# State-space layer, multi-head latent attention and final RMS norm over 2048 tokens

A Trainium2 kernel in Tile, and a series of changes to it. Each change is traced through the code, then its result is given.

The kernel runs a state-space (Mamba) layer, then latent attention with 16 heads over 2048 tokens, and last an output projection with a final norm. In `heads`, each job is a head and a block of 512 queries: `maxima` finds the causal row maxima in PSUM and sends them, negated, through `m_d` into rows 96:98 of the query tile, and `scores` then takes two key blocks per step, with keys on partitions. ScalarE writes the exponential to `x` and its F16 high half to `u[:, 0]` of a `PTs` tile, and VectorE or GpSimd writes the remainder to `u[:, 1]`. `values` multiplies both halves by the value tile a few steps later, when the `held` list is longer than `HELD`. TensorE instructions keep the order of the code under `manual_schedule`, and Tile derives the waits between engines from the reads and writes that the code traces.

## The inputs

The reference program's inputs, by name, type and shape:

~~~text
x: float32 [1, 2048, 1024]
positions: int32 [1, 2048]
g_pre: float32 [2, 1024]
ssm_w_in: float32 [1, 1024, 5152]
ssm_conv_w: float32 [1, 4, 3072]
ssm_conv_b: float32 [1, 3072]
ssm_dt_bias: float32 [1, 32]
ssm_A_log: float32 [1, 32]
ssm_D: float32 [1, 32]
ssm_g_out: float32 [1, 2048]
ssm_w_out: float32 [1, 2048, 1024]
kv_g_in: float32 [1024]
kv_w_down: float32 [1024, 288]
kv_g_latent: float32 [256]
kv_w_up: float32 [256, 2048]
mla_w_in: float32 [1, 1024, 1408]
mla_g_q: float32 [1, 384]
mla_w_uq: float32 [1, 384, 1536]
mla_w_out: float32 [1, 1024, 1024]
g_final: float32 [1024]
~~~

## The kernel

This version passes the check below. Parts that the changes do not touch are left out, as marked.

~~~python
from contextlib import ExitStack, nullcontext
from itertools import zip_longest
import numpy as np
import concourse.bass as bass
import concourse.tile as tile
from concourse import mybir
from concourse._compat import with_exitstack
F32 = mybir.dt.float32
F32R = mybir.dt.float32r
BF16 = mybir.dt.bfloat16
F16 = mybir.dt.float16
I32 = mybir.dt.int32
AF = mybir.ActivationFunctionType
ALU = mybir.AluOpType
AX = mybir.AxisListType
PSUM = bass.MemoryType.PSUM
DRAM = bass.MemoryType.DRAM
P = 128
T = 2048
D = 1024
DI = 2048
G = 4
H = 32
NH = 16
EPS = 1e-6
TB = 512
NB = T // TB
KD = D // P
NEG = -1.0e30
WRAW = 5
WSP = 5
AHEAD = 10
UPS = (0, 1, 2, 3, 6, 4, 5)
SZ = 4
EV0 = ['big', 'Xp', 'big', 'Sp', 'wsp']
EV1 = ['big', 'yT', 'Xp', 'big', 'Sp']
HELD = 3
READY = 6
ROOM = 1600, 500, 250
TURN = 3
MSCALE = 64.0
LN16 = 2.772588722239781
MAGIC = 12582912.0
XSCALE = 1024.0
CSCALE = 2048.0
TINY = 2.0 ** -100
TWO_PI = 6.283185307179586
PI_LO = 3.1415925
INV = [
    1.0, 0.5623413324356079, 0.3162277638912201, 0.17782793939113617,
    0.10000000149011612, 0.05623413249850273, 0.03162277489900589, 0.017782794311642647,
    0.009999999776482582, 0.005623413249850273, 0.003162277629598975, 0.0017782794311642647,
    0.0010000000474974513, 0.000562341301701963, 0.0003162277571391314, 0.00017782794020604342,
]
PACKED = (("ident", P), ("triu", P), ("mask", P), ("g0", KD), ("go", 16), ("cw", 96), ("cb", 24),
          ("g1", KD), ("gk", KD), ("gkl", 2), ("gqs", 3), ("inv", 1),
          ("dtb", H), ("ea", H), ("Dsk", H))
PACK = sum(n for _, n in PACKED)
C1, C2, C3 = 6.28125, 1.93500518798828125e-3, 3.01991598196e-7
class Net:
    def __init__(self, tc, a):
        self.tc, self.nc, self.a = tc, tc.nc, a
        self.n = 0
        self.late = ["y", "Xd", "st0", "st1", "y", "Xd", "st2", "st3"]
    def name(self, s):
        self.n += 1
        return f"{s}_{self.n}"
    def t(self, pool, tag, shape, dt=F32, bufs=None):
        return pool.tile(shape, dt, name=self.name(tag), tag=tag, bufs=bufs)
    def mm3(self, out, l_hi, l_lo, r_hi, r_lo, start, stop):
        mm = self.nc.tensor.matmul
        mm(out, l_hi, r_hi, start=start, stop=False)
        mm(out, l_hi, r_lo, start=False, stop=False)
        mm(out, l_lo, r_hi, start=False, stop=stop)
    def sweep(self, nk, banks, weights, product, evacuate):
        ni, w = len(banks), {}
        order = [(k, i) for i in range(ni) for k in (0, 1)]
        order += [(k, i) for k in range(2, nk - 2) for i in range(ni)]
        order += [(k, i) for i in range(ni) for k in (nk - 2, nk - 1)]
        for n, (k, i) in enumerate(order):
            if k not in w:
                w[k] = weights(k)
            product(banks[i], k, i, w[k], k == 0, k == nk - 1)
# ... lines 84 to 87 left out
    def split(self, hi, lo, src, scale=None):
        nc = self.nc
        if scale is None:
            nc.scalar.activation(hi, src, AF.Copy)
            nc.vector.tensor_tensor(lo, src, hi.bitcast(F32), ALU.subtract)
        else:
            nc.scalar.activation(hi, src, AF.Copy, scale=scale)
            nc.vector.scalar_tensor_tensor(lo, src, scale, hi.bitcast(F32), ALU.mult, ALU.subtract)
    def pair16(self, hi, lo, src, scale=1.0):
        self.nc.scalar.activation(hi, src, AF.Copy, scale=scale)
        self.nc.vector.scalar_tensor_tensor(lo, src, scale, hi, ALU.mult, ALU.subtract)
    def kept(self, d, k, made, last):
        if k not in made:
            with self.tc.high_priority(AHEAD):
                c = min(2, last - k)
                u = self.t(self.wp, "wsp", [P, c, 2, d.shape[3]], F16, bufs=WSP)
                self.nc.sync.dma_start(u, d[k:k + c].rearrange("k p s c -> p k s c"))
            for j in range(c):
                made[k + j] = u[:, j, 0], u[:, j, 1]
        return made[k]
    def kept_late(self, d):
        with self.tc.high_priority(AHEAD):
            tag = self.late[0]
            self.late = self.late[1:] + self.late[:1]
            u = self.t(self.sp, tag, [P, 2, TB], F16, bufs=1 if tag[:2] == "st" else 2)
            self.nc.sync.dma_start(u, d)
        return u[:, 0], u[:, 1]
    def powers(self, ss, n, up, down):
        v = self.nc.vector
        ps = self.t(self.pp, "tr", [P, TB], bufs=4)
        self.nc.tensor.matmul(ps[:, :n], self.ones, ss, start=True, stop=True)
        x = self.t(self.sm, "pwx", [P, 4])[:, :n]
        v.tensor_scalar(x, ps[:, :n], 1e-30, None, ALU.max)
        e, f = (self.t(self.sm, f"pw{i}", [P, 4], I32)[:, :n] for i in range(2))
        v.tensor_scalar(e, x.bitcast(I32), 23, None, ALU.logical_shift_right)
# ... lines 123 to 128 left out
    def w_in(self, kind, g, k):
        w = self.a["ssm_w_in"][k * P:(k + 1) * P]
        if kind == 0:
            return w[:, DI + DI:DI + DI + 1024].rearrange("p (n q c) -> p n q c", n=2, q=G)[:, :, g, :]
        c0 = (2 - kind) * DI + g * 512
        return w[:, c0:c0 + 512]
    def scan(self, g, kinds, place, hold=False, early=0):
        nc = self.nc
        ss = self.t(self.sm, "ss", [P, 3, 4], bufs=2)
        todo = [(kind, i, 4 if kind == 0 else 2) for kind in kinds for i in range(2 if kind == 0 else 4)]
        def fetch(kind, i, per):
            x, n = place(kind), D // per
            for j in range(per):
                d = x[:, j * n:(j + 1) * n]
                nc.sync.dma_start(d.rearrange("p (n c) -> p n c", n=2) if kind == 0 else d,
                                  self.w_in(kind, g, per * i + j))
                if hold:
                    self.held[kind, g, per * i + j] = d
            return x
        ready = []
        for m, (kind, i, per) in enumerate(todo):
            while len(ready) < min(m + 1 + early, len(todo)):
                ready.append(fetch(*todo[len(ready)]))
            junk = self.t(self.sp, "yt", [P, D], BF16, bufs=2)
            nc.scalar.activation(junk, ready[m], AF.Square, accum_out=ss[:, kind, i:i + 1])
            if i == KD // per - 1:
                if kind == 0:
                    nc.vector.tensor_tensor(ss[:, 0, 0:1], ss[:, 0, 0:1], ss[:, 0, 1:2], ALU.add)
                else:
                    nc.vector.tensor_reduce(ss[:, kind, 0:1], ss[:, kind, :], AX.X, ALU.add)
            yield
        lo, hi = kinds[0], kinds[-1] + 1
# ... lines 161 to 165 left out
    def settle(self):
        for d, u in self.owed:
            self.nc.sync.dma_start(d, u)
        self.owed = []
    def wpair(self, b, kind, g, k, w):
        if k in w:
            return w.pop(k)
        nc, n = self.nc, 256 if kind == 0 else 512
        with self.tc.high_priority(AHEAD):
            u = self.t(self.wp, "wsp", [P, 2, 2, n], F16, bufs=WSP)
            d = self.wi_d[kind][g, k // 2]
            if b == 0:
                raws = []
                for j in range(2):
                    raw = self.held.pop((kind, g, k + j), None)
                    if raw is None:
                        raw = self.t(self.wp, "wraw", [P, TB], bufs=WRAW)[:, :n]
                        nc.sync.dma_start(raw.rearrange("p (n c) -> p n c", n=2) if kind == 0 else raw,
# ... lines 184 to 194 left out
    def rsqrt(self, pool, ms, n):
# ... lines 196 to 210 left out
        return y
    def rows_rms(self, tiles, junk, width):
        nc = self.nc
        ms = self.t(self.sm, "ms", [P, 4])
        for i, (x, j) in enumerate(zip(tiles, junk)):
            nc.scalar.activation(j, x, AF.Square, scale=float(width) ** -0.5,
                                 accum_out=ms[:, i:i + 1])
        return self.rsqrt(self.sm, ms[:, :len(tiles)], len(tiles))
    def transposed(self, tiles, k, tag="tr"):
        ps = self.t(self.pp, tag, [P, TB], bufs=4)
        for i, x in enumerate(tiles):
            self.nc.tensor.transpose(ps[:, i * P:(i + 1) * P], x[:, k * P:(k + 1) * P], self.ident)
        return ps
    def constants(self, cp):
        nc, a = self.nc, self.a
        self.pack = cp.tile([P, PACK], F32, name="pack")
        self.idb = cp.tile([P, P], BF16, name="idb")
        self.mk = cp.tile([P, P], BF16, name="mk")
        at = 0
        for name, n in PACKED:
            setattr(self, name, self.pack[:, at:at + n])
            at += n
    def layer_constants(self, cp):
# ... lines 234 to 238 left out
        self.ones_r = cp.tile([P, P], F32R, name="ones")
        self.ones = self.ones_r.bitcast(F32)
        nc.vector.memset(self.ones, 1.0)
        self.halo = cp.tile([P, 24, 3], F32, name="halo")
        nc.vector.memset(self.halo, 0.0)
        self.halfpi = cp.tile([P, 1], F32, name="halfpi")
        nc.vector.memset(self.halfpi, TWO_PI / 4)
        self.wdt = cp.tile([P, KD, 2, H], F16, name="wdt")
        self.up, self.down = (cp.tile([P, G, 3], F32, name=n) for n in ("up", "down"))
        self.half = cp.tile([P, G], F32, name="half")
        self.xdown = cp.tile([P, 1], F32, name="xdown")
        self.gou, self.wod = (cp.tile([P, n], F32, name=m) for m, n in (("gou", 16), ("wod", G)))
        self.ku = cp.tile([P, 1], F32, name="ku")
        self.gains = cp.tile([P, 2 * KD + 2 + 3 + 2], F32, name="gains")
# ... lines 253 to 256 left out
        self.mdown = cp.tile([P, 5], F32, name="mdown")
        self.kdown, self.qdown, self.ddown, self.gdown, self.ghalf = (self.mdown[:, i:i + 1] for i in range(5))
        self.dtdown = cp.tile([P, 1], F32, name="dtdown")
# ... lines 260 to 275 left out
    def layers(self):
        with ExitStack() as ctx:
            tc = self.tc
            early = ExitStack()
            self.hh = early.enter_context(tc.tile_pool(name="hh", bufs=8, side="right"))
            self.wp = ctx.enter_context(tc.tile_pool(name="wp", bufs=4))
            self.sp = ctx.enter_context(tc.tile_pool(name="sp", bufs=2))
            cp = ctx.enter_context(tc.tile_pool(name="fc", bufs=1))
            self.fd = ctx.enter_context(tc.tile_pool(name="fd", bufs=2, space=DRAM))
            self.mamba(cp)
            self.mla(early)
    def mamba(self, cp):
# ... lines 288 to 296 left out
        first += [self.t(self.sp, "yT", [P, D], bufs=4) for _ in range(4)]
        def later(kind):
            return self.t(self.hh, "hx", [P, D], bufs=4)
        def together(*parts):
            for group in zip_longest(*parts):
                yield
        def beneath(part, *others):
            for _ in part:
                for other in others:
                    next(other, None)
                yield
        def behind(part, n):
            for _ in range(n):
                yield
            yield from part
# ... lines 312 to 318 left out
        def thinned(part, n):
            for m, _ in enumerate(part):
                yield
                if m % n == n - 1:
                    yield
# ... lines 324 to 364 left out
    def second_weights(self):
# ... lines 366 to 368 left out
        def make(todo):
            raws = []
            for m, (src, gain, d) in enumerate(todo):
# ... lines 372 to 381 left out
                yield
        def rows(w, k, c0, n):
            return w[k * P:(k + 1) * P, c0:c0 + n]
        w_in = a["mla_w_in"]
# ... lines 386 to 435 left out
    def second_powers(self):
        nc, v, a = self.nc, self.nc.vector, self.a
        ss, first = self.t(self.sm, "hs", [P, 53], bufs=1), (0, 4, 13, 21, 45)
        def rows(w, k, c0, n):
            return w[k * P:(k + 1) * P, c0:c0 + n]
        pieces = [(rows(a["kv_w_up"], k, c * TB, TB), self.gkl[:, k:k + 1], ((0, 0, TB),))
# ... lines 442 to 505 left out
    def prep(self, b, gain=None, tag="tr", each=4):
        xs = self.xn.pop(b)
        self.xT[b] = []
        for k in range(KD):
            ps = self.transposed(xs, k, tag)
            u = self.t(self.xq, "xT", [P, 2, TB], F16, bufs=8)
            self.pair16(u[:, 0, :], u[:, 1, :], ps, XSCALE if gain is None else gain[:, k:k + 1])
            self.xT[b].append(u)
            if k % each == each - 1:
                yield
# ... lines 516 to 520 left out
            def weights(k):
                return self.wpair(b, kind, g, k, made)
            def product(bank, k, i, w, start, stop):
                s = slice(i * P, (i + 1) * P)
                self.mm3(bank, w[0][:, s], w[1][:, s], xT[k][:, 0, :], xT[k][:, 1, :], start, stop)
# ... lines 526 to 545 left out
        def weights(k):
            return self.wpair(b, 2, g, k, made)
        def product(bank, k, i, w, start, stop):
            s = slice(i * P, (i + 1) * P)
            self.mm3(bank, xT[k][:, 0, s], xT[k][:, 1, s], *w, start, stop)
        def evacuate(bank, i):
            sz = self.t(self.sp, "sz", [P, TB], bufs=SZ)
            nc.scalar.activation(sz, bank, AF.Tanh, scale=self.half[:, g:g + 1])
            nc.vector.scalar_tensor_tensor(sz, sz, 1.0, bank, ALU.add, ALU.mult)
            out.append(sz)
        yield from self.sweep(KD, banks, weights, product, evacuate)
        self.sz[b, g] = out
    def rows_out(self, g, n, j):
        r0 = g * 512 + j * P
        return self.a["ssm_w_out"][r0:r0 + P, n * TB:(n + 1) * TB]
    def out_power(self, g):
# ... lines 562 to 576 left out
        yield
    def w_out(self, b, g, n, j, made):
        if j in made:
            return made.pop(j)
# ... lines 581 to 613 left out
            def weights(j):
                return self.w_out(b, g, n, j, made)
            def product(bank, j, i, w, start, stop):
                self.mm3(bank, yT[i][:, 0, j, :], yT[i][:, 1, j, :], *w, start, stop)
            def evacuate(bank, i):
                hv = hs[i][:, n * 512:(n + 1) * 512]
                nc.vector.scalar_tensor_tensor(hv, bank, rr[:, i:i + 1], hv, ALU.mult, ALU.add)
# ... lines 621 to 624 left out
    def steps(self, b):
# ... lines 626 to 640 left out
        def tmp(tag):
            return self.t(self.sp, tag, [P, P])
        def b4(x):
            return x.unsqueeze(1).to_broadcast([P, 4, H])
        def v4(x):
            return x.rearrange("p (c h) -> p c h", c=4)
# ... lines 647 to 674 left out
        d = self.fd.tile([P, P], F32, name=self.name("cumT"), tag="cumT")
# ... lines 676 to 678 left out
    def ssd(self, b, g):
# ... lines 680 to 685 left out
        def v8(x):
            return x.rearrange("p (h d) -> p h d", h=8)
        def pair(tag, n, bufs):
            return self.t(self.sp, tag, [P, 2, n], F32R, bufs=bufs)
        def halves(u, x):
            act(u[:, 0], x, AF.Copy)
            nc.gpsimd.tensor_tensor(u[:, 1], x, u[:, 0].bitcast(F32), ALU.subtract)
            return u
        def turn(y):
            ps = self.t(self.pp, "tr", [P, TB], bufs=4)
            for j in range(4):
                nc.tensor.transpose(ps[:, j * P:(j + 1) * P], y[:, j * P:(j + 1) * P], self.ident)
            u = self.t(self.sp, "yT", [P, 2, 4, P], F16 if b else F32R, bufs=4)
            (self.pair16 if b else self.split)(u[:, 0], u[:, 1], ps.rearrange("p (j t) -> p j t", j=4))
            self.yT[b, g].append(u)
# ... lines 701 to 703 left out
        for c in range(4):
            s = slice(c * P, (c + 1) * P)
            h0 = c * H + g * 8
            def heads(x):
                return x[:, h0:h0 + 8].unsqueeze(2).to_broadcast([P, 8, 64])
            first = b == 0 and c == 0
            last = b == NB - 1 and c == 3
            def between():
                pi = self.t(self.pp, "tr", [P, TB], bufs=4)
                self.mm3(pi, Ct[:, 0], Ct[:, 1], old[:, 0], old[:, 1], True, True)
                t = self.t(self.sp, "yt", [P, TB], bufs=2)
                v.tensor_tensor(v8(t), v8(pi), heads(ecum), ALU.mult)
                return t
            E = self.t(self.sp, "big", [P, D], bufs=2).rearrange("p (h t) -> p h t", h=8)
# ... lines 718 to 726 left out
            CB = self.t(self.sp, "CB", [P, P], bufs=2)
# ... lines 728 to 802 left out
    def ev(self, dt=F32R):
        self.evs = self.evs[1:] + self.evs[:1]
        tag = self.evs[0]
        if tag == "wsp":
            return self.t(self.wp, tag, [P, 2, TB], dt, bufs=WSP)
        bufs = {"big": 2, "yT": 4}.get(tag, 1)
        return self.t(self.sp, tag, [P, 2, TB], dt, bufs=bufs)
    def mla(self, early):
        def go(part, n=99):
            for _ in range(n):
                if next(part, self) is self:
                    break
# ... lines 815 to 870 left out
    def rope(self, p1, p2, cos, sin, d1, d2, n, t0, scale=1.0):
        nc, v = self.nc, self.nc.vector
        for pa, fa, pb, fb, op, d in ((p1, cos, p2, sin, ALU.subtract, d1), (p1, sin, p2, cos, ALU.add, d2)):
            x = self.t(self.sp, "cacc", [P, TB], bufs=2)
            y = self.t(self.sp, "craw", [P, TB], bufs=3)
            v.tensor_tensor(x[:n], pa[:n], fa[:n], ALU.mult)
            v.tensor_tensor(y[:n], pb[:n], fb[:n], ALU.mult)
            v.tensor_tensor(x[:n], x[:n], y[:n], op)
            u = self.ev(F16)
            self.pair16(u[:n, 0, :], u[:n, 1, :], x[:n], scale)
            nc.gpsimd.dma_start(d[:, :, t0:t0 + TB], u[:n])
    def token_gemm(self, xT, w, width, tag):
        banks = [self.t(self.pp, tag, [P, TB], bufs=4) for _ in range(4)]
        for k in range(KD):
            u = w(k)
            for i in range(4):
                s = slice(i * P, (i + 1) * P)
                self.mm3(banks[i][:, :width], xT[k][:, 0, s], xT[k][:, 1, s],
                         u[0][:, :width], u[1][:, :width], k == 0, k == KD - 1)
        return banks
    def latent(self, banks, width, total, down):
        nc = self.nc
        raw = [self.t(self.sp, "xs", [P, TB], bufs=8) for _ in range(4)]
        for i in range(4):
            nc.scalar.activation(raw[i][:, :total], banks[i][:, :total], AF.Copy, scale=down)
        nrm = [x[:, :width] for x in raw]
        r = self.rows_rms(nrm, [self.t(self.sp, "yt", [P, D], BF16, bufs=2)[:, :width] for _ in raw], width)
        for i in range(4):
            nc.vector.tensor_scalar(nrm[i], nrm[i], r[:, i:i + 1], None, ALU.mult)
        return nrm, raw
    def turned(self, nrm, scale, tag):
        out = []
        for k in range(nrm[0].shape[1] // P):
            ps = self.transposed(nrm, k)
            u = self.t(self.sp, tag, [P, 2, TB], F16, bufs=4)
            self.pair16(u[:, 0], u[:, 1], ps, scale)
            out.append((u[:, 0], u[:, 1]))
        return out
    def mla_kv_down(self, b, tables):
        nc, made = self.nc, {}
        banks = self.token_gemm(self.xT[NB + b], lambda k: self.kept(self.wd_d, k, made, KD), 288, "mm")
        nrm, raw = self.latent(banks, 256, 288, self.ddown)
        yield
        self.cT = self.turned(nrm, CSCALE, "BC")
        pk = []
        for j in range(2):
            ps = self.t(self.pp, "tr", [P, TB], bufs=4)
            for i in range(4):
                nc.tensor.transpose(ps[0:16, i * P:(i + 1) * P], raw[i][:, 256 + 16 * j:272 + 16 * j], self.ident)
            pk.append(ps)
        self.rope(pk[0], pk[1], *tables, self.kr_d[0:16], self.kr_d[16:32], 16, b * TB, self.ku[:16])
    def mla_cq(self, b):
        made = {}
        banks = self.token_gemm(self.xT[NB + b], lambda k: self.kept(self.wq_d, k, made, KD), 384, "tr")
        nrm, _ = self.latent(banks, 384, 384, self.gdown)
        yield
        self.qT += self.turned(nrm, XSCALE, "yT")
    def mla_gate(self, b, n):
        nc, v, xT, t0, made = self.nc, self.nc.vector, self.xT[NB + b], b * TB, {}
        banks = [self.t(self.pp, "mm" if n == 0 else "tr", [P, TB], bufs=4) for _ in range(4)]
        def weights(k):
            return self.kept_late(self.wg_d[n][k]) if b + n else self.kept(self.wg_d[n], k, made, KD)
        def product(bank, k, i, w, start, stop):
            s = slice(i * P, (i + 1) * P)
            self.mm3(bank, w[0][:, s], w[1][:, s], xT[k][:, 0, :], xT[k][:, 1, :], start, stop)
        def evacuate(bank, i):
            sz = self.t(self.sp, "xs", [P, TB], bufs=8)
            nc.scalar.activation(sz, bank, AF.Tanh, scale=self.ghalf)
            v.scalar_tensor_tensor(sz, sz, 1.0, bank, ALU.add, ALU.mult)
            r0 = n * 512 + i * P
            (nc.sync if b == NB - 1 else nc.gpsimd).dma_start(self.gate_d[r0:r0 + P, t0:t0 + TB], sz)
        yield from self.sweep(KD, banks, weights, product, evacuate)
    def mla_up(self, b, tables):
        nc, cT, t0 = self.nc, self.cT, b * TB
        def bank(tag):
            return self.t(self.pp, tag, [P, TB], bufs=4)
        def chan(xT, u, i, tag):
            ps, s = bank(tag), slice(i * P, (i + 1) * P)
            for k, x in enumerate(xT):
                self.mm3(ps, u[k][0][:, s], u[k][1][:, s], x[0], x[1], k == 0, k == len(xT) - 1)
            return ps
        def out(ps, d, scale):
            u = self.ev(F16)
            self.pair16(u[:, 0, :], u[:, 1, :], ps, scale)
            nc.gpsimd.dma_start(d[:, :, t0:t0 + TB], u)
        def groups():
            for n in UPS:
                made, nk = {}, 2 if n < 4 else 3
                yield n, [self.kept(self.wu_d[n], k, made, nk) for k in range(nk)]
        todo = groups()
        ahead = next(todo)
        while ahead:
            (n, w), ahead = ahead, next(todo, None)
            qT = self.qT
            for i in range(2 if n == 6 else 4):
# ... lines 966 to 968 left out
                elif n < 4:
# ... lines 970 to 974 left out
                    self.pair16(uv[:, :, 1, :], uv[:, :, 0, :], ps.rearrange("p (h d) -> p h d", h=8), 2.0 ** -15)
                    c0 = (n - 2) * 1024
                    nc.gpsimd.dma_start(self.v_d[t0 + i * P:t0 + (i + 1) * P, c0:c0 + 1024], u)
                elif n < 6:
                    out(chan(qT, w, i, "mm"), self.qn_d[r0:r0 + P], self.qdown)
                else:
                    self.rope(chan(qT, w, i, "mm"), chan(qT, w, i + 2, "mm"), *tables, self.q1_d[i * P:(i + 1) * P],
                              self.q2_d[i * P:(i + 1) * P], P, t0, self.qdown)
                yield
    def open_heads(self):
        nc = self.nc
        self.tail = ExitStack()
        self.hp = self.tail.enter_context(
            self.tc.tile_pool(name="hp", bufs=2, side="right", reuse_waits="tile"))
# ... lines 989 to 992 left out
        for i in range(2):
            nc.gpsimd.memset(self.keys[i][96:98, 0, :], MSCALE)
            nc.gpsimd.memset(self.vals[i][:, :, 128:130], 2.0 ** -14)
        self.load_k(0, 0, NB - 1)
    def load_vq(self):
        self.load_k(0, NB - 1, NB)
        self.load_q(0, 0)
        self.load_v(0)
        self.load_q(0, 1)
    def load_k(self, h, lo, hi):
        nc, ts, K = self.nc, slice(lo * TB, hi * TB), self.keys[h % 2]
        nc.sync.dma_start(K[0:64, :, ts], self.kn_d[h * 64:(h + 1) * 64, :, ts])
        nc.sync.dma_start(K[64:96, :, ts], self.kr_d[:, :, ts])
    def load_v(self, h):
        V = self.vals[h % 2]
        self.nc.sync.dma_start(V[:, :, 0:128], self.v_d[:, h * P:(h + 1) * P].rearrange("(k p) d -> p k d", p=P))
    def load_q(self, h, n):
        nc, ts = self.nc, slice(n * TB, (n + 1) * TB)
        Q = self.quer[h, n] = self.t(self.xq, "xT", [98, 2, TB], F16, bufs=8)
        nc.sync.dma_start(Q[0:64], self.qn_d[h * 64:(h + 1) * 64, :, ts])
        nc.sync.dma_start(Q[64:80], self.q1_d[h * 16:(h + 1) * 16, :, ts])
        nc.sync.dma_start(Q[80:96], self.q2_d[h * 16:(h + 1) * 16, :, ts])
    def load_wo(self, k):
        raw = self.t(self.wo, "wr", [P, 2, TB], bufs=4)
        self.nc.sync.dma_start(raw.rearrange("p n c -> p (n c)"), self.a["mla_w_out"][k * P:(k + 1) * P, :])
        self.wraw.append(raw)
    def attention(self):
        with ExitStack() as ctx:
            self.wo = self.tail.enter_context(self.tc.tile_pool(name="wo", bufs=1, side="right", reuse_waits="tile"))
            self.wraw = []
            sp = ctx.enter_context(self.tc.tile_pool(name="asp", bufs=2, reuse_waits="tile"))
            self.ap = ctx.enter_context(self.tc.tile_pool(name="ap", bufs=2, space=PSUM, reuse_waits="tile"))
            with self.tc.manual_schedule(engines={mybir.EngineType.PE}):
                self.heads(sp)
    def heads(self, sp):
        nc, v, act, mm = self.nc, self.nc.vector, self.nc.scalar.activation, self.nc.tensor.matmul
        keys, vals, quer = self.keys, self.vals, self.quer
        turned = [self.t(sp, f"nm{i}", [P, 32], F16, bufs=1) for i in range(3)]
        ln16 = self.t(sp, "ln16", [P, 1], bufs=1)
        nc.gpsimd.memset(ln16, LN16)
        for u in turned:
            nc.gpsimd.memset(u, 0.0)
        fence = self.t(sp, "fence", [P, 2 * TB + P], BF16, bufs=1)
        nc.gpsimd.memset(fence[:, :2 * TB], 0.0)
        nc.gpsimd.tensor_copy(fence[:, 2 * TB:], self.mk)
        def cuts(kv):
            first = kv if kv <= 2 * TB else TB if kv <= 3 * TB else 2 * TB
            return [(0, first)] + ([(first, kv - first)] if kv > first else [])
        jobs = [(h, qb) for h in range(NH) for qb in range(NB)]
        chunks, ends, cols = [], [], [0]
        for n, (h, qb) in enumerate(jobs):
            for j in range(4):
                parts = cuts(qb * TB + (j + 1) * P)
                for i, (c0, w) in enumerate(parts):
                    chunks.append((n, j, i, c0, w, i == len(parts) - 1))
                    cols.append(cols[-1] + w + P)
            ends.append(len(chunks))
        duos = [(n, kb) for n, (h, qb) in enumerate(jobs) for kb in range(0, 4 * qb + 4, 2)]
        due = [cols[ends[duos[min(i + (READY if i > 8 else 3), len(duos) - 1)][0]]] for i in range(len(duos))]
        for i in range(len(duos) - 2, -1, -1):
            n, kb = duos[i + 1]
            left = kb - 4 * jobs[n][1]
            due[i] = max(due[i], due[i + 1] - (ROOM[0] if left < 0 else ROOM[1 + left // 2]))
        peak, outs, pairs = {}, {}, {}
        def bank():
            return self.t(self.ap, "s", [P, 2, TB], bufs=3)
        def maxima(n, j, i, c0, w, last):
            h, qb = jobs[n]
            if (j, i) == (0, 0):
                peak[n] = self.t(sp, "mx", [P, 2, 4], bufs=4)
                if n + 2 < len(jobs):
                    self.load_q(*jobs[n + 2])
            Q, K, qs = quer[h, qb], keys[h % 2], slice(j * P, (j + 1) * P)
            s = bank().rearrange("p a b -> p (a b)")
            for at in range(0, w, TB):
                c = min(TB, w - at)
                mm(s[:, at:at + c], Q[0:96, 0, qs], K[0:96, 0, c0 + at:c0 + at + c], start=True, stop=True)
            at = 2 * TB + P - w if last else 0
            junk = self.t(sp, "junk", [P, 2 * TB], BF16, bufs=1)
            v.tensor_tensor_reduce(junk[:, :w], s[:, :w], fence[:, at:at + w], -1.0 / MSCALE,
                                   peak[n][:, i - 1, j:j + 1] if i else 3.0e38, ALU.add, ALU.min,
                                   accum_out=peak[n][:, i, j:j + 1])
            if last and j == 3:
                e = peak.pop(n)[:, i]
                u = turned[n % 3]
                act(u[:, 0:4], e, AF.Copy)
                nc.gpsimd.tensor_tensor(u[:, 4:8], e, u[:, 0:4], ALU.subtract)
                r = self.t(sp, "rT", [P, 32], F16, bufs=2)
                v.transpose(r, u)
                nc.sync.dma_start(self.m_d[n], r)
                rows = self.m_d[n].rearrange("(g r) q -> r g q", r=32)
                for k in range(2):
                    nc.sync.dma_start(quer[h, qb][96 + k:97 + k, 0, :].rearrange("p (j g q) -> p j g q", j=4, q=32),
                                      rows[4 * k:4 * k + 4].unsqueeze(0))
        def scores(n, kb):
            h, qb = jobs[n]
            Q, K, s = quer[h, qb], keys[h % 2], bank()
            ja, jb = max(kb - 4 * qb, 0), max(kb + 1 - 4 * qb, 0)
            at, end = ja * P, 2 * TB - jb * P
            for b, j in enumerate((ja, jb)):
                ks, c = slice((kb + b) * P, (kb + b + 1) * P), slice(j * P, TB)
                o = s[:, 1, 0:TB - j * P] if b else s[:, 0, c]
                mm(o, K[0:98, 0, ks], Q[0:98, 0, c], start=True, stop=False)
                mm(o, K[0:96, 0, ks], Q[0:96, 1, c], start=False, stop=False)
                mm(o, K[0:96, 1, ks], Q[0:96, 0, c], start=False, stop=kb < 4 * qb)
                if kb >= 4 * qb:
                    mm(o[:, 0:P], self.mk, self.idb, start=False, stop=True)
            s = s.rearrange("p a b -> p (a b)")[:, at:end]
            x = self.t(sp, "x", [P, 2 * TB], bufs=3)
            act(x[:, at:end], s, AF.Exp, bias=ln16)
            u = self.t(sp, "PTs", [P, 2, 2 * TB], F16, bufs=HELD + 2)
            act(u[:, 0, at:end], x[:, at:end], AF.Copy)
            if kb < 4 * qb:
                lows(u, x, at, end, nc.gpsimd)
            else:
                fresh.append((u, x, at, end, v))
            return u
        def lows(u, x, at, end, engine):
            cut = [at, TB, end] if engine is nc.gpsimd else [at, end]
            for a, b in zip(cut, cut[1:]):
                engine.tensor_tensor(u[:, 1, a:b], x[:, a:b], u[:, 0, a:b], ALU.subtract)
        def values(n, kb, u):
            h, qb = jobs[n]
            V = vals[h % 2]
            if kb == 0:
                outs[n] = self.t(self.ap, "o", [P, 4, P], bufs=2)
            for b in range(2):
                k = kb + b
                jj = max(k - 4 * qb, 0)
                for j in range(jj, 4):
                    o = outs[n][:, j]
                    at = TB + (j - jj) * P if b else j * P
                    hi, lo = u[:, 0, at:at + P], u[:, 1, at:at + P]
                    mm(o[:, 0:64], hi, V[:, k, 0:64], start=k == 0 and j == 0, stop=False, skip_group_check=True)
                    mm(o[:, 0:65], hi, V[:, k, 64:129], start=False, stop=False, skip_group_check=True)
                    mm(o[:, 0:65], lo, V[:, k, 64:129], start=False, stop=k == 4 * qb + j, skip_group_check=True)
            if kb == 4 * qb + 2:
                finish(n)
            if kb == 4 * NB - 2 and h + 2 < NH:
                self.load_k(h + 2, 0, NB)
                self.load_v(h + 2)
        def finish(n):
            h, qb = jobs[n]
            O = outs.pop(n)
            ri = self.t(sp, "ri", [P, 4], bufs=2)
            v.reciprocal(ri, O[:, :, 64])
            if (h // 2, qb) not in pairs:
                pairs[h // 2, qb] = self.t(sp, "Op", [P, 4, 2, 64], bufs=6)
            v.tensor_tensor(pairs[h // 2, qb][:, :, h % 2, :], O[:, :, 0:64],
                            ri.unsqueeze(2).to_broadcast([P, 4, 64]), ALU.mult)
            if h % 2:
                later.append((step[0] + TURN, lambda: store(h, qb)))
        def store(h, qb):
            op = pairs.pop((h // 2, qb))
            ps = bank()[:, 0]
            for j in range(4):
                nc.tensor.transpose(ps[:, j * P:(j + 1) * P], op[:, j].rearrange("p h d -> p (h d)"), self.ident)
            o = self.t(sp, "Os", [P, TB], bufs=2)
            act(o, ps, AF.Copy)
            r0 = (h // 2) * P
            done = nc.sync.dma_start(self.o_d[r0:r0 + P, qb * TB:(qb + 1) * TB], o)
            if h == NH - 3:
                with self.tc.issue_after(done.ins):
                    self.load_wo(qb)
        step, later, held, fresh, made = [0], [], [], [], 0
        self.load_k(1, 0, NB)
        self.load_v(1)
        def waiting():
            for at, f in list(later):
                if at <= step[0]:
                    later.remove((at, f))
                    f()
        for i, (n, kb) in enumerate(duos):
            step[0] = i
            while cols[made] < due[i]:
                maxima(*chunks[made])
                made += 1
            waiting()
            if fresh:
                lows(*fresh.pop())
            held.append((n, kb, scores(n, kb)))
            if len(held) > HELD:
                values(*held.pop(0))
        lows(*fresh.pop())
        while held:
            step[0] += 1
            values(*held.pop(0))
            waiting()
        while later:
            step[0] += 1
            waiting()
    def back(self):
        nc, a, v, hp = self.nc, self.a, self.nc.vector, self.hp
        with ExitStack() as ctx:
            sp = ctx.enter_context(self.tc.tile_pool(name="bsp", bufs=2, reuse_waits="tile"))
            self.sp = sp
            us = self.t(self.sm, "us", [P, KD])
            nc.sync.dma_start(us, self.us_d.rearrange("(k p) -> p k", p=P))
            W = []
            def weights(k):
                if 2 <= k < 6:
                    W.append(self.t(self.wo, "W", [P, 2, 2, TB], F32R, bufs=4))
                elif k % 2 == 0:
                    pair = self.t(hp, f"K{k // 6}", [P, 2, 2, 2, TB], F32R, bufs=1)
                    W.extend((pair[:, 0], pair[:, 1]))
                hi, lo = W[k][:, :, 0], W[k][:, :, 1]
                nc.scalar.activation(hi, self.wraw[k], AF.Copy)
                nc.gpsimd.tensor_tensor(lo, self.wraw[k], hi.bitcast(F32), ALU.subtract)
                if k + 4 < KD:
                    self.load_wo(k + 4)
            def gated(b, k):
                early = b == 0 and k < 2
                ts, rows = slice(b * TB, (b + 1) * TB), slice(k * P, (k + 1) * P)
                if early:
# ... lines 1207 to 1217 left out
            def bank(n):
                return self.t(self.pp, ("mm", "tr")[n], [P, TB], bufs=4)
            def products(ps, u, k, i, n):
                s = slice(i * P, (i + 1) * P)
                self.mm3(ps, u[:, 0, s], u[:, 1, s], W[k][:, n, 0], W[k][:, n, 1], k == 0, k == KD - 1)
            def residual(h, ps, n):
                hv = h[:, n * 512:(n + 1) * 512]
                v.tensor_tensor(hv, hv, ps, ALU.add)
            def final(b, tiles, at):
                r = self.rows_rms(tiles, [self.t(sp, "junk", [P, D], BF16, bufs=2) for _ in tiles], D)
                for i, h in enumerate(tiles):
                    r0 = b * TB + (at + i) * P
                    v.scalar_tensor_tensor(h, h, r[:, i:i + 1], gf, ALU.mult, ALU.mult)
                    nc.sync.dma_start(a["out"][r0:r0 + P, :], h)
            def rows(b):
                hs = [self.t(sp, "h", [P, D], bufs=5) for _ in range(4)]
                for i in range(4):
                    r0 = b * TB + i * P
                    nc.sync.dma_start(hs[i], self.h_d[r0:r0 + P, :])
                return hs
            banks = {(n, i): bank(n) for n in range(2) for i in range(4)}
            for k in range(KD):
# ... lines 1240 to 1244 left out
                if k == 2:
                    gf = sp.tile([P, D], F32, name="gf")
# ... lines 1247 to 1266 left out
            for i, h in enumerate(hs):
                ms = self.t(sp, "ms", [P, 2], bufs=2)
                for n in range(2):
# ... lines 1270 to 1272 left out
                    residual(h, ps, n)
                    nc.scalar.activation(self.t(sp, "junk", [P, D], BF16, bufs=2)[:, :512], hv, AF.Square,
                                         scale=float(D) ** -0.5, accum_out=ms[:, n:n + 1])
                    if n == 0:
                        v.tensor_tensor(hv, hv, gf[:, :512], ALU.mult)
                v.tensor_tensor(ms[:, 0:1], ms[:, 0:1], ms[:, 1:2], ALU.add)
                r = self.rsqrt(self.sm, ms[:, 0:1], 1)
                lo, hi, r0 = h[:, :512], h[:, 512:], (NB - 1) * TB + i * P
                nc.scalar.activation(lo, lo, AF.Copy, scale=r)
                nc.sync.dma_start(a["out"][r0:r0 + P, :512], lo)
                v.scalar_tensor_tensor(hi, hi, r, gf[:, 512:], ALU.mult, ALU.mult)
                nc.sync.dma_start(a["out"][r0:r0 + P, 512:], hi)
    def run(self):
        tc = self.tc
        with ExitStack() as whole:
            cp = whole.enter_context(tc.tile_pool(name="const", bufs=1))
            dp = whole.enter_context(tc.tile_pool(name="dram", bufs=1, space=DRAM))
            banks = ExitStack()
            self.pp = banks.enter_context(tc.tile_pool(name="pp", bufs=4, space=PSUM, reuse_waits="tile"))
            self.sm = whole.enter_context(tc.tile_pool(name="sm", bufs=4))
            self.constants(cp)
            self.h_d = dp.tile([T, D], F32, name="h_d")
            self.gate_d = dp.tile([D, T], F32, name="gate_d")
            self.o_d = dp.tile([D, T], F32, name="o_d")
            self.m_d = dp.tile([NH * NB, P, 32], F16, name="m_d")
            self.qn_d = dp.tile([1024, 2, T], F16, name="qn_d")
            self.q1_d = dp.tile([256, 2, T], F16, name="q1_d")
            self.q2_d = dp.tile([256, 2, T], F16, name="q2_d")
            self.kn_d = dp.tile([1024, 2, T], F16, name="kn_d")
            self.kr_d = dp.tile([32, 2, T], F16, name="kr_d")
            self.v_d = dp.tile([T, 2048], F16, name="v_d")
            self.wd_d = dp.tile([KD, P, 2, 288], F16, name="wd_d")
            self.wq_d = dp.tile([KD, P, 2, 384], F16, name="wq_d")
            self.wg_d = [dp.tile([KD, P, 2, TB], F16, name=f"wg{n}_d") for n in range(2)]
            self.wu_d = [dp.tile([2 if n < 4 else 3, P, 2, TB], F16, name=f"wu{n}_d") for n in range(7)]
            self.us_d = dp.tile([1024], F32, name="us_d")
            self.wi_d = [dp.tile([G, KD // 2, P, 2, 2, n], F16, name=f"wi{i}_d") for i, n in enumerate((256, 512, 512))]
            self.wo_d = dp.tile([G, 2, 2, P, 2, 2, TB], F16, name="wo_d")
            self.xq = whole.enter_context(tc.tile_pool(name="xq", bufs=8, side="right"))
# ... lines 1312 to 1314 left out
            self.pp = banks.enter_context(tc.tile_pool(name="pe", bufs=4, space=PSUM, reuse_waits="tile"))
# ... lines 1316 to 1318 left out
def layout(x, positions, g_pre, ssm_w_in, ssm_conv_w, ssm_conv_b, ssm_dt_bias, ssm_A_log, ssm_D,
           ssm_g_out, ssm_w_out, kv_g_in, kv_w_down, kv_g_latent, kv_w_up, mla_w_in, mla_g_q,
           mla_w_uq, mla_w_out, g_final):
    def cols(v):
        return np.asarray(v).reshape(-1, P).T
    i = np.arange(P)
    up = np.asarray(kv_w_up).reshape(256, NH, 2, 64)
    uq = np.asarray(mla_w_uq)[0].reshape(384, NH, 96)
    pack = {
# ... lines 1328 to 1330 left out
        "inv": np.tile(np.array(INV, np.float32), P // 16)[:, None],
# ... lines 1332 to 1334 left out
        "dtb": np.tile(np.asarray(ssm_dt_bias), (P, 1)), "ea": np.tile(np.asarray(ssm_A_log), (P, 1)),
        "Dsk": np.tile(np.asarray(ssm_D), (P, 1)),
# ... lines 1337 to 1349 left out
def kernel(**inputs):
# ... lines 1351 to 1355 left out
    for k, v in arrays.items():
        aps[k] = nc.dram_tensor(f"in_{k}_dram", v.shape, mybir.dt.from_np(v.dtype), kind="ExternalInput").ap()
    aps["out"] = nc.dram_tensor("out_0_dram", (T, D), F32, kind="ExternalOutput").ap()
# ... lines 1359 to 1363 left out
~~~

## The check

Each version is built for the chip and then run in the instruction-level simulator with its race detector on. The run must end, and the outputs must be finite and agree with the reference within bounds. A version can fail by a data race (a PSUM bank conflict among them), a semaphore race, a deadlock, NaN or inf, wrong values, a read of memory that it has not written, or a refusal by the build. The simulator fills memory that was never written with NaN and refuses most reads of bytes that still belong to an earlier tile. Tile gives a tile its slot at its first write; tiles of one tag take their slots in the order in which the code first writes them, while other ready work may be reordered; a deadlock over slots is found when the kernel is built.

## Change 1, to the kernel above

~~~diff
--- before.py
+++ after.py
@@ -34,10 +34,9 @@
 SZ = 4
 EV0 = ['big', 'Xp', 'big', 'Sp', 'wsp']
 EV1 = ['big', 'yT', 'Xp', 'big', 'Sp']
-HELD = 3
-READY = 6
-ROOM = 1600, 500, 250
-TURN = 3
+HELD = 2
+READY = 4
+TURN = 2
 MSCALE = 64.0
 LN16 = 2.772588722239781
 MAGIC = 12582912.0
@@ -1027,14 +1026,12 @@
     def heads(self, sp):
         nc, v, act, mm = self.nc, self.nc.vector, self.nc.scalar.activation, self.nc.tensor.matmul
         keys, vals, quer = self.keys, self.vals, self.quer
-        turned = [self.t(sp, f"nm{i}", [P, 32], F16, bufs=1) for i in range(3)]
-        ln16 = self.t(sp, "ln16", [P, 1], bufs=1)
-        nc.gpsimd.memset(ln16, LN16)
+        turned = [self.t(sp, f"nm{i}", [P, 32], F16, bufs=1) for i in range(2)]
         for u in turned:
             nc.gpsimd.memset(u, 0.0)
-        fence = self.t(sp, "fence", [P, 2 * TB + P], BF16, bufs=1)
-        nc.gpsimd.memset(fence[:, :2 * TB], 0.0)
-        nc.gpsimd.tensor_copy(fence[:, 2 * TB:], self.mk)
+        fence = self.t(sp, "fence", [P, 2 * TB], BF16, bufs=1)
+        nc.gpsimd.memset(fence[:, :2 * TB - P], 0.0)
+        nc.gpsimd.tensor_copy(fence[:, 2 * TB - P:], self.mk)
         def cuts(kv):
             first = kv if kv <= 2 * TB else TB if kv <= 3 * TB else 2 * TB
             return [(0, first)] + ([(first, kv - first)] if kv > first else [])
@@ -1045,21 +1042,19 @@
                 parts = cuts(qb * TB + (j + 1) * P)
                 for i, (c0, w) in enumerate(parts):
                     chunks.append((n, j, i, c0, w, i == len(parts) - 1))
-                    cols.append(cols[-1] + w + P)
+                    cols.append(cols[-1] + w)
             ends.append(len(chunks))
         duos = [(n, kb) for n, (h, qb) in enumerate(jobs) for kb in range(0, 4 * qb + 4, 2)]
-        due = [cols[ends[duos[min(i + (READY if i > 8 else 3), len(duos) - 1)][0]]] for i in range(len(duos))]
+        due = [cols[ends[duos[min(i + READY, len(duos) - 1)][0]]] for i in range(len(duos))]
         for i in range(len(duos) - 2, -1, -1):
-            n, kb = duos[i + 1]
-            left = kb - 4 * jobs[n][1]
-            due[i] = max(due[i], due[i + 1] - (ROOM[0] if left < 0 else ROOM[1 + left // 2]))
+            due[i] = max(due[i], due[i + 1] - (3 * TB if i < 20 else 2 * TB))
         peak, outs, pairs = {}, {}, {}
         def bank():
             return self.t(self.ap, "s", [P, 2, TB], bufs=3)
         def maxima(n, j, i, c0, w, last):
             h, qb = jobs[n]
             if (j, i) == (0, 0):
-                peak[n] = self.t(sp, "mx", [P, 2, 4], bufs=4)
+                peak[n] = self.t(sp, "mx", [P, 4, 2], bufs=3)
                 if n + 2 < len(jobs):
                     self.load_q(*jobs[n + 2])
             Q, K, qs = quer[h, qb], keys[h % 2], slice(j * P, (j + 1) * P)
@@ -1067,16 +1062,24 @@
             for at in range(0, w, TB):
                 c = min(TB, w - at)
                 mm(s[:, at:at + c], Q[0:96, 0, qs], K[0:96, 0, c0 + at:c0 + at + c], start=True, stop=True)
-            at = 2 * TB + P - w if last else 0
-            junk = self.t(sp, "junk", [P, 2 * TB], BF16, bufs=1)
-            v.tensor_tensor_reduce(junk[:, :w], s[:, :w], fence[:, at:at + w], -1.0 / MSCALE,
-                                   peak[n][:, i - 1, j:j + 1] if i else 3.0e38, ALU.add, ALU.min,
-                                   accum_out=peak[n][:, i, j:j + 1])
+            if last:
+                junk = self.t(sp, "junk", [P, 2 * TB], BF16, bufs=1)
+                v.tensor_tensor_reduce(junk[:, :w], s[:, :w], fence[:, 2 * TB - w:], 1.0, -3.0e38, ALU.add, ALU.max,
+                                       accum_out=peak[n][:, j, i:i + 1])
+            else:
+                v.tensor_reduce(peak[n][:, j, i:i + 1], s[:, :w], AX.X, ALU.max)
             if last and j == 3:
-                e = peak.pop(n)[:, i]
-                u = turned[n % 3]
-                act(u[:, 0:4], e, AF.Copy)
-                nc.gpsimd.tensor_tensor(u[:, 4:8], e, u[:, 0:4], ALU.subtract)
+                m = peak.pop(n)
+                if i:
+                    x = self.t(sp, "m", [P, 4], bufs=2)
+                    v.tensor_tensor(x, m[:, :, 0], m[:, :, 1], ALU.max)
+                else:
+                    x = m[:, :, 0]
+                e = self.t(sp, "me", [P, 4], bufs=2)
+                v.tensor_scalar(e, x, -1.0 / MSCALE, LN16 / MSCALE, ALU.mult, ALU.add)
+                u = turned[n % 2]
+                v.tensor_copy(u[:, 0:4], e)
+                v.tensor_tensor(u[:, 4:8], e, u[:, 0:4], ALU.subtract)
                 r = self.t(sp, "rT", [P, 32], F16, bufs=2)
                 v.transpose(r, u)
                 nc.sync.dma_start(self.m_d[n], r)
@@ -1099,17 +1102,13 @@
                     mm(o[:, 0:P], self.mk, self.idb, start=False, stop=True)
             s = s.rearrange("p a b -> p (a b)")[:, at:end]
             x = self.t(sp, "x", [P, 2 * TB], bufs=3)
-            act(x[:, at:end], s, AF.Exp, bias=ln16)
+            act(x[:, at:end], s, AF.Exp)
             u = self.t(sp, "PTs", [P, 2, 2 * TB], F16, bufs=HELD + 2)
             act(u[:, 0, at:end], x[:, at:end], AF.Copy)
-            if kb < 4 * qb:
-                lows(u, x, at, end, nc.gpsimd)
-            else:
-                fresh.append((u, x, at, end, v))
-            return u
-        def lows(u, x, at, end, engine):
-            cut = [at, TB, end] if engine is nc.gpsimd else [at, end]
-            for a, b in zip(cut, cut[1:]):
+            return u, x, at, end
+        def lows(n, kb, u, x, at, end):
+            far = kb < 4 * jobs[n][1] and kb % 4 == 2
+            for engine, a, b in ((nc.gpsimd if far else v, at, TB), (nc.gpsimd, TB, end)):
                 engine.tensor_tensor(u[:, 1, a:b], x[:, a:b], u[:, 0, a:b], ALU.subtract)
         def values(n, kb, u):
             h, qb = jobs[n]
@@ -1170,7 +1169,9 @@
             waiting()
             if fresh:
                 lows(*fresh.pop())
-            held.append((n, kb, scores(n, kb)))
+            made_now = scores(n, kb)
+            fresh.append((n, kb, *made_now))
+            held.append((n, kb, made_now[0]))
             if len(held) > HELD:
                 values(*held.pop(0))
         lows(*fresh.pop())
~~~

The change lowers HELD, READY and TURN, moves the causal fence and LN16 into a max-based reduction, re-paces the maxima, and defers every lows call by one step. Two things are to be checked: whether rows 96:98 of each query tile receive LN16 minus the causal row maximum, scaled by MSCALE, before scores reads them, and whether lows fills u[:, 1] of each PTs tile before values reads it.

`fence` has 1024 columns, the last 128 copied from `mk`, so `fence[:, 2 * TB - w:]` has `w` columns and masks the last 128 keys, the diagonal block of a row's last chunk. For `qb` 2 and 3 every row has two chunks, and the two columns of `m` are joined by `ALU.max`. `e` is (LN16 - max) / 64; its F16 halves go to columns 0:4 and 4:8 of `u`, through `m_d[n]` to rows 96 and 97. Those key rows hold 64, so the product is LN16 - max. `due[i]` covers all chunks of the job of duo i + 4, hence of duo i, so these writes are traced before `scores` reads them and Tile orders the read.

Each step appends one entry to `fresh`, and the next step pops it; the call after the loop takes the last. `values` for duo i comes at step i + 2 or in the drain, after its `lows` at i + 1. The two ranges, `at` to 512 and 512 to `end`, are all the columns that `values` slices.

Verdict: it passes the check.

Result: the version passed the check.

## Change 2, on top of change 1

~~~diff
--- before.py
+++ after.py
@@ -1097,9 +1097,7 @@
                 o = s[:, 1, 0:TB - j * P] if b else s[:, 0, c]
                 mm(o, K[0:98, 0, ks], Q[0:98, 0, c], start=True, stop=False)
                 mm(o, K[0:96, 0, ks], Q[0:96, 1, c], start=False, stop=False)
-                mm(o, K[0:96, 1, ks], Q[0:96, 0, c], start=False, stop=kb < 4 * qb)
-                if kb >= 4 * qb:
-                    mm(o[:, 0:P], self.mk, self.idb, start=False, stop=True)
+                mm(o, K[0:96, 1, ks], Q[0:96, 0, c], start=False, stop=True)
             s = s.rearrange("p a b -> p (a b)")[:, at:end]
             x = self.t(sp, "x", [P, 2 * TB], bufs=3)
             act(x[:, at:end], s, AF.Exp)
@@ -1107,8 +1105,15 @@
             act(u[:, 0, at:end], x[:, at:end], AF.Copy)
             return u, x, at, end
         def lows(n, kb, u, x, at, end):
-            far = kb < 4 * jobs[n][1] and kb % 4 == 2
-            for engine, a, b in ((nc.gpsimd if far else v, at, TB), (nc.gpsimd, TB, end)):
+            if kb >= 4 * jobs[n][1]:
+                v.tensor_tensor(u[:, 1, at:end], x[:, at:end], u[:, 0, at:end], ALU.subtract)
+                width = TB - at
+                for k in range(2):
+                    edge = u[:, k, at:at + 2 * width].rearrange("p (b q) -> p b q", b=2)[:, :, 0:P]
+                    nc.gpsimd.affine_select(edge, edge, [[0, 2], [1, P]], ALU.is_ge, 0.0, base=0,
+                                            channel_multiplier=-1)
+                return
+            for engine, a, b in ((nc.gpsimd if kb % 4 else v, at, TB), (nc.gpsimd, TB, end)):
                 engine.tensor_tensor(u[:, 1, a:b], x[:, a:b], u[:, 0, a:b], ALU.subtract)
         def values(n, kb, u):
             h, qb = jobs[n]
~~~

The change drops the mask matmul from scores and instead zeroes part of both halves of each diagonal PTs tile with affine_select in lows. Two things are to be checked: whether edge and its affine_select condition cover exactly the key-after-query entries of both diagonal blocks, and whether those entries, whose scores the causal maximum does not bound, are finite zeros in both halves when values reads them.

In a diagonal duo `at` is 0 or 256, and the view has two halves of `TB - at` columns. Their first `P` columns are `at:at + P` and 512:640, the two blocks whose keys and queries coincide. With `channel_multiplier=-1` the condition is query column minus key partition at least 0, so exactly the later keys get 0.0. The first place holds.

`affine_select` stands in `lows`, one step after `scores`. In `scores(0, 0)`, where `at` is 0 and `end` is 896, `act(x[:, at:end], s, AF.Exp)` now takes unmasked scores. Rows 96:98 subtract a maximum over causal keys only; for query 0 that is key 0 alone. The 127 later keys in its column have no upper limit, and past an exponent of 88.7 the fp32 result is inf. `u[:, 0]` is then inf and the subtraction inf - inf.

The selection writes 0.0 over those entries in both halves before `values`, so the sums there do not read them. Where an exponent is that large, Exp has already produced a value that is not finite, which the check refuses.

Verdict: it produces NaN or inf.

Result: the version produced NaN or inf.

~~~text
NonfiniteError: dt.float32@s_4038_21758_set:[[1024, 128], [1, 896]]_acted has 140 nonfinite elements, 0.1220703125%
~~~

## Change 3, on top of change 1

~~~diff
--- before.py
+++ after.py
@@ -34,7 +34,7 @@
 SZ = 4
 EV0 = ['big', 'Xp', 'big', 'Sp', 'wsp']
 EV1 = ['big', 'yT', 'Xp', 'big', 'Sp']
-HELD = 2
+HELD = 3
 READY = 4
 TURN = 2
 MSCALE = 64.0
@@ -1029,9 +1029,6 @@
         turned = [self.t(sp, f"nm{i}", [P, 32], F16, bufs=1) for i in range(2)]
         for u in turned:
             nc.gpsimd.memset(u, 0.0)
-        fence = self.t(sp, "fence", [P, 2 * TB], BF16, bufs=1)
-        nc.gpsimd.memset(fence[:, :2 * TB - P], 0.0)
-        nc.gpsimd.tensor_copy(fence[:, 2 * TB - P:], self.mk)
         def cuts(kv):
             first = kv if kv <= 2 * TB else TB if kv <= 3 * TB else 2 * TB
             return [(0, first)] + ([(first, kv - first)] if kv > first else [])
@@ -1061,13 +1058,11 @@
             s = bank().rearrange("p a b -> p (a b)")
             for at in range(0, w, TB):
                 c = min(TB, w - at)
-                mm(s[:, at:at + c], Q[0:96, 0, qs], K[0:96, 0, c0 + at:c0 + at + c], start=True, stop=True)
-            if last:
-                junk = self.t(sp, "junk", [P, 2 * TB], BF16, bufs=1)
-                v.tensor_tensor_reduce(junk[:, :w], s[:, :w], fence[:, 2 * TB - w:], 1.0, -3.0e38, ALU.add, ALU.max,
-                                       accum_out=peak[n][:, j, i:i + 1])
-            else:
-                v.tensor_reduce(peak[n][:, j, i:i + 1], s[:, :w], AX.X, ALU.max)
+                diag = last and at + c == w
+                mm(s[:, at:at + c], Q[0:96, 0, qs], K[0:96, 0, c0 + at:c0 + at + c], start=True, stop=not diag)
+                if diag:
+                    mm(s[:, w - P:w], self.idb, self.mk, start=False, stop=True)
+            v.tensor_reduce(peak[n][:, j, i:i + 1], s[:, :w], AX.X, ALU.max)
             if last and j == 3:
                 m = peak.pop(n)
                 if i:
@@ -1105,11 +1100,13 @@
             act(x[:, at:end], s, AF.Exp)
             u = self.t(sp, "PTs", [P, 2, 2 * TB], F16, bufs=HELD + 2)
             act(u[:, 0, at:end], x[:, at:end], AF.Copy)
-            return u, x, at, end
-        def lows(n, kb, u, x, at, end):
-            far = kb < 4 * jobs[n][1] and kb % 4 == 2
-            for engine, a, b in ((nc.gpsimd if far else v, at, TB), (nc.gpsimd, TB, end)):
-                engine.tensor_tensor(u[:, 1, a:b], x[:, a:b], u[:, 0, a:b], ALU.subtract)
+            if kb < 4 * qb:
+                lows(u, x, at, end, nc.gpsimd)
+            else:
+                fresh.append((u, x, at, end, v))
+            return u
+        def lows(u, x, at, end, engine):
+            engine.tensor_tensor(u[:, 1, at:end], x[:, at:end], u[:, 0, at:end], ALU.subtract)
         def values(n, kb, u):
             h, qb = jobs[n]
             V = vals[h % 2]
@@ -1167,11 +1164,7 @@
                 maxima(*chunks[made])
                 made += 1
             waiting()
-            if fresh:
-                lows(*fresh.pop())
-            made_now = scores(n, kb)
-            fresh.append((n, kb, *made_now))
-            held.append((n, kb, made_now[0]))
+            held.append((n, kb, scores(n, kb)))
             if len(held) > HELD:
                 values(*held.pop(0))
         lows(*fresh.pop())
~~~

The change raises HELD to 3, replaces the fence by a mask matmul in maxima, and has scores call lows directly or queue diagonal tiles in fresh. Two things are to be checked: whether the idb by mk matmul adds the mask, untransposed, to the last P columns of s[:, :w], and whether u[:, 1] of every PTs tile queued in fresh is written before values reads it.

A matmul gives `lhsT.T @ rhs`, as the Trainium skill's page "TensorE: Matmul & The Clock Gate" states, so `self.idb` by `self.mk` is `mk` itself, query by key. `w` is a multiple of 128, so `s[:, w - P:w]` lies inside the last `TB` piece, which the `start=True` matmul has just written, and `start=False` adds to it. The first place holds.

`scores` calls `lows` at once only for `kb < 4 * qb`. Duo 0, job 0 with `kb` 0, fails that test, so it goes into `fresh`, and so does duo 1. The loop body holds no pop of `fresh`; the only one follows the loop. The 64 jobs queue two diagonal tiles each, 128 entries, and one is ever popped, the last.

At step 3 `held` has four entries, more than `HELD`, and `values` takes duo 0. Its `lo`, `u[:, 1, at:at + P]`, feeds a matmul, yet only `u[:, 0]` of this first `PTs` tile was written. The simulator refuses that read; a chip would multiply stale bytes.

Verdict: it reads memory that it has not written, or goes out of bounds.

Result: the version read memory that it had not written, or went out of bounds.

~~~text
RuntimeError: Attempt to read data for sbuf tensor PTs_4029_21766 (id: 3071) accessed memory that's potentially conflicting with
  - wsp_3975_21436 (line 68, 
~~~

## Change 4, on top of change 1

~~~diff
--- before.py
+++ after.py
@@ -1029,9 +1029,6 @@
         turned = [self.t(sp, f"nm{i}", [P, 32], F16, bufs=1) for i in range(2)]
         for u in turned:
             nc.gpsimd.memset(u, 0.0)
-        fence = self.t(sp, "fence", [P, 2 * TB], BF16, bufs=1)
-        nc.gpsimd.memset(fence[:, :2 * TB - P], 0.0)
-        nc.gpsimd.tensor_copy(fence[:, 2 * TB - P:], self.mk)
         def cuts(kv):
             first = kv if kv <= 2 * TB else TB if kv <= 3 * TB else 2 * TB
             return [(0, first)] + ([(first, kv - first)] if kv > first else [])
@@ -1061,13 +1058,11 @@
             s = bank().rearrange("p a b -> p (a b)")
             for at in range(0, w, TB):
                 c = min(TB, w - at)
-                mm(s[:, at:at + c], Q[0:96, 0, qs], K[0:96, 0, c0 + at:c0 + at + c], start=True, stop=True)
-            if last:
-                junk = self.t(sp, "junk", [P, 2 * TB], BF16, bufs=1)
-                v.tensor_tensor_reduce(junk[:, :w], s[:, :w], fence[:, 2 * TB - w:], 1.0, -3.0e38, ALU.add, ALU.max,
-                                       accum_out=peak[n][:, j, i:i + 1])
-            else:
-                v.tensor_reduce(peak[n][:, j, i:i + 1], s[:, :w], AX.X, ALU.max)
+                diag = last and at + c == w
+                mm(s[:, at:at + c], Q[0:96, 0, qs], K[0:96, 0, c0 + at:c0 + at + c], start=True, stop=not diag)
+                if diag:
+                    mm(s[:, w - P:w], self.idb, self.mk, start=False, stop=True)
+            v.tensor_reduce(peak[n][:, j, i:i + 1], s[:, :w], AX.X, ALU.max)
             if last and j == 3:
                 m = peak.pop(n)
                 if i:
@@ -1097,19 +1092,15 @@
                 o = s[:, 1, 0:TB - j * P] if b else s[:, 0, c]
                 mm(o, K[0:98, 0, ks], Q[0:98, 0, c], start=True, stop=False)
                 mm(o, K[0:96, 0, ks], Q[0:96, 1, c], start=False, stop=False)
-                mm(o, K[0:96, 1, ks], Q[0:96, 0, c], start=False, stop=kb < 4 * qb)
-                if kb >= 4 * qb:
-                    mm(o[:, 0:P], self.mk, self.idb, start=False, stop=True)
+                mm(o, K[0:96, 1, ks], Q[0:96, 0, c], start=False, stop=True)
             s = s.rearrange("p a b -> p (a b)")[:, at:end]
             x = self.t(sp, "x", [P, 2 * TB], bufs=3)
             act(x[:, at:end], s, AF.Exp)
             u = self.t(sp, "PTs", [P, 2, 2 * TB], F16, bufs=HELD + 2)
             act(u[:, 0, at:end], x[:, at:end], AF.Copy)
-            return u, x, at, end
-        def lows(n, kb, u, x, at, end):
-            far = kb < 4 * jobs[n][1] and kb % 4 == 2
-            for engine, a, b in ((nc.gpsimd if far else v, at, TB), (nc.gpsimd, TB, end)):
-                engine.tensor_tensor(u[:, 1, a:b], x[:, a:b], u[:, 0, a:b], ALU.subtract)
+            v.tensor_tensor(u[:, 1, at:TB], x[:, at:TB], u[:, 0, at:TB], ALU.subtract)
+            nc.gpsimd.tensor_tensor(u[:, 1, TB:end], x[:, TB:end], u[:, 0, TB:end], ALU.subtract)
+            return u
         def values(n, kb, u):
             h, qb = jobs[n]
             V = vals[h % 2]
@@ -1153,7 +1144,7 @@
             if h == NH - 3:
                 with self.tc.issue_after(done.ins):
                     self.load_wo(qb)
-        step, later, held, fresh, made = [0], [], [], [], 0
+        step, later, held, made = [0], [], [], 0
         self.load_k(1, 0, NB)
         self.load_v(1)
         def waiting():
@@ -1167,14 +1158,9 @@
                 maxima(*chunks[made])
                 made += 1
             waiting()
-            if fresh:
-                lows(*fresh.pop())
-            made_now = scores(n, kb)
-            fresh.append((n, kb, *made_now))
-            held.append((n, kb, made_now[0]))
+            held.append((n, kb, scores(n, kb)))
             if len(held) > HELD:
                 values(*held.pop(0))
-        lows(*fresh.pop())
         while held:
             step[0] += 1
             values(*held.pop(0))
~~~

The change masks maxima with a matmul instead of the fence, removes the mask matmul from scores, and computes the low halves inside scores, without lows and fresh. Two things are to be checked: whether the idb by mk matmul masks the right P columns of s before the tensor_reduce, and whether keys later than a query have zero weight in the PTs tiles that values reads.

`self.idb` as `lhsT` is the identity, so `mm(s[:, w - P:w], self.idb, self.mk, ...)` adds `mk` with queries on partitions. `diag` is true only for the piece that ends at `w`; that piece starts its own bank with `start=True` and is at least 128 columns wide, so the mask lands on the diagonal block before `tensor_reduce`. The maxima are causal.

In `scores` the three matmuls of each half now end with `stop=True`, and nothing adds `mk`. For job 0 and `kb` 0, `s` covers 896 columns. Query 0's maximum is its score with key 0, while 127 later keys stand in its column, unmasked and with no known upper bound. `act(x[:, at:end], s, AF.Exp)` overflows fp32 once an exponent passes 88.7, and writes inf to `x`.

There is a second fault: later keys whose exponential stays finite can keep a positive weight, so `values` sums them and the output is not causal. Exp of duo 0 runs at step 0 and `values` of duo 0 is traced at step 2, so the non-finite result is met first.

Verdict: it produces NaN or inf.

Result: the version produced NaN or inf.

~~~text
NonfiniteError: dt.float32@s_4027_21755_set:[[1024, 128], [1, 896]]_acted has 140 nonfinite elements, 0.1220703125%
~~~

## Change 5, to the kernel above

~~~diff
--- before.py
+++ after.py
@@ -1173,7 +1173,6 @@
             held.append((n, kb, scores(n, kb)))
             if len(held) > HELD:
                 values(*held.pop(0))
-        lows(*fresh.pop())
         while held:
             step[0] += 1
             values(*held.pop(0))
~~~

The change removes the lows(*fresh.pop()) call that stands between the loop over duos and the loop that drains held. Two things are to be checked: whether every entry that scores appends to fresh is popped by a later turn of the duos loop, and whether u[:, 1] of the last PTs tile is written before values reads it in the drain.

`jobs` has 64 entries and each head has 2 + 4 + 6 + 8 duos, so `duos` runs from 0 to 319. The pop `if fresh:` stands before `scores` in a turn, so an entry queued at step i is served at step i + 1. Duo 318, `kb` 12 of the last job, is queued and popped at step 319. Duo 319 has `kb` 14 with `qb` 3; 14 is not below 12, so `scores` appends it to `fresh` in the last turn. No turn follows, and the entry stays there.

After the loop `held` keeps three duos, 317, 318 and 319. The first got its low half inside `scores`, the second from the pop at step 319. The third `values` call of the drain slices `lo` from `u[:, 1]`, columns 256 to 640, of duo 319's tile, where only `u[:, 0]` was written.

`PTs` has `HELD + 2`, five slots, so this tile stands in a slot that an earlier `PTs` tile filled. The low half still holds that tile's bytes, and the simulator refuses the read; a chip would add a stale remainder.

Verdict: it reads memory that it has not written, or goes out of bounds.

Result: the version read memory that it had not written, or went out of bounds.

~~~text
RuntimeError: Attempt to read data for sbuf tensor PTs_6150_35547 (id: 4406) accessed memory that's potentially conflicting with
  - PTs_6131_35362 (line 69, 
~~~
